# A change to a kernel

A Trainium2 kernel in raw Bass. Each change is traced through the code before it is run; then its result is given, and at the end why.

## The inputs

From the reference program:

~~~python
D_MODEL = 1024
BATCH = 1
SEQ = 1024
DEPTH = 2
DEC_BATCH = 8
DEC_SEQ = 4
PAST_LEN = 4096
PAGE_SIZE = 128
N_MIXERS = 2
N_ATTN_LAYERS = (DEPTH + 1) // 2
N_MLSTM_LAYERS = DEPTH // 2
N_META = 16
EPS = 1e-6
ATT_HEADS = 16
ATT_KV_HEADS = 4
ATT_GROUP = ATT_HEADS // ATT_KV_HEADS
ATT_HEAD_DIM = D_MODEL // ATT_HEADS
WINDOW = 128
ATT_BLOCK = 128
NUM_BUCKETS = 32
MAX_DISTANCE = 128
ML_HEADS = 4
ML_DK = (D_MODEL // 2) // ML_HEADS
ML_DV = D_MODEL // ML_HEADS
ML_CHUNK = 64
GATE_SOFTCAP = 15.0
D_FF = 4 * D_MODEL
kernel_name = "hybrid_swa_sink_mlstm_decoder_step"
~~~

The reference program's inputs, by name, type and shape:

~~~text
x_prompt: float32 [1, 1024, 1024]
x_sample: float32 [8, 4, 1024]
cache_k: float32 [1, 8, 128, 4, 64]
cache_v: float32 [1, 8, 128, 4, 64]
state_C: float32 [1, 8, 4, 128, 256]
state_n: float32 [1, 8, 4, 128]
state_m: float32 [1, 8, 4]
meta_tokens: float32 [16, 1024]
rel_table: float32 [32, 16]
norm_mix: float32 [2, 1024]
norm_mlp: float32 [2, 1024]
attn_w_qkv: float32 [1, 1024, 1536]
attn_q_norm: float32 [1, 64]
attn_k_norm: float32 [1, 64]
attn_sinks: float32 [1, 16]
attn_w_o: float32 [1, 1024, 1024]
mlstm_w_in: float32 [1, 1024, 3072]
mlstm_w_gate: float32 [1, 1024, 8]
mlstm_b_gate: float32 [1, 8]
mlstm_out_norm: float32 [1, 1024]
mlstm_w_out: float32 [1, 1024, 1024]
mlp_w_up: float32 [2, 1024, 4096]
mlp_w_down: float32 [2, 4096, 1024]
~~~

## The kernel

This version passes the check below. Parts that the changes do not touch are left out, as marked.

~~~python
from contextlib import ExitStack
import numpy as np
import concourse.bass as bass
from concourse import mybir
F32 = mybir.dt.float32
F32R = mybir.dt.float32r
ACT = mybir.ActivationFunctionType
ALU = mybir.AluOpType
AX = mybir.AxisListType.X
P = 128
D = 1024
KC = D // P
SEQ, META, NB, NS = 1024, 16, 8, 4
SAMPLE = NB * NS
BLK = 128
NBLK = SEQ // BLK
COL_S = SEQ
COL_M = SEQ + SAMPLE
T = SEQ + SAMPLE + META
TG = 358
TP = 3 * TG
TG1 = COL_M // 3
TILES = NBLK + 1
LAST = SAMPLE + META
EPS = 1e-6
QH, KH, HD, WIN = 16, 4, 64, 128
MH, DK, DV = 4, 128, 256
VH = DV + 1
FF = 4096
SLICES = 8
NEG = -1e30
CAP = 15.0
# ... lines 33 to 35 left out
U_IN = U_MLP0 + 8 * SLICES
# ... lines 37 to 40 left out
N_IN = N_MLP0 + 12 * SLICES
# ... lines 42 to 87 left out
def scan_constant():
    keep = np.ones((MH, TP), np.float32)
# ... lines 90 to 98 left out
CONST_COLS = _n
def build(nc, a, out, scratch):
    with ExitStack() as ctx:
        R0 = 16512
# ... lines 103 to 109 left out
        BUF = 4320
        RC = R4 + 4 * BUF
        def at(name, offset, shape, dt=F32):
            return nc.alloc_sbuf_tensor_at(name, shape, dt, offset=offset)
        x = at("x", R0, [P, KC, TP])
        x_tok = at("x_tok", R1, [P, TILES, D])
        h_hi = at("h_hi", R1, [P, KC, TP], F32R)
        h_lo = at("h_lo", R2, [P, KC, TP], F32R)
# ... lines 118 to 127 left out
        rstd = at("rstd", R4 + 2 * BUF, [P, 3, TG])
# ... lines 129 to 134 left out
        bias = at("bias", R0 + 8608 + 9216, [P, QH, 2 * BLK])
# ... lines 136 to 138 left out
        at_c = RC + (CONST_COLS * 4 + 31) // 32 * 32
        gains = at("gains", at_c, [P, 5, KC])
# ... lines 141 to 147 left out
        gain_of = (0, 2, 1, 3)
        ident = cst[:, slice(*CONST_AT["ident"])]
        ones = cst[:, slice(*CONST_AT["ones"])]
        head_ones = cst[:, slice(*CONST_AT["head_ones"])]
        ps = ctx.enter_context(nc.psum_tensor("ps", [P, 8, 512], F32))
        def grp(ap):
            return ap.rearrange("p (g n) -> p g n", g=3)
        def grp1(ap):
            return ap[:, 0:COL_M].rearrange("p (g n) -> p g n", g=3)
        def rstd1(rows=slice(0, P)):
            return grp1(rstd[rows, :, :].rearrange("p g n -> p (g n)"))
        def sem(name):
            return ctx.enter_context(nc.semaphore(name))
# ... lines 161 to 167 left out
        out_ready = sem("out_ready")
        out_free = sem("out_free")
        norm_sq, norm_acc, norm_summed = sem("norm_sq"), sem("norm_acc"), sem("norm_summed")
        norm_ln, norm_rstd = sem("norm_ln"), sem("norm_rstd")
        norm_hi, norm_lo = sem("norm_hi"), sem("norm_lo")
# ... lines 173 to 209 left out
        def out_banks(n):
            return 3 * (n % 2)
# ... lines 212 to 235 left out
        def pe_unit(pe, u, n, hi, lo, sides=None, first_norm=None, side_at=(2, 4, 6), w=TG):
            pe.wait_ge(w_lo_ready, u + 1)
            if n >= 2:
                pe.wait_ge(out_free, n - 1)
            for k in range(KC):
                if first_norm is not None:
                    pe.wait_ge(norm_lo, KC * first_norm + k + 1)
                if sides and k in side_at:
                    sides(side_at.index(k))
                last = chunk_mms(u % 4, k, 8, slice(0, P), out_banks(n), hi, lo, k, k == 0, k == KC - 1, w)
            last.then_inc(out_ready, 1)
        def norm_cols(m):
            return slice(0, COL_M if m == 3 else TP)
        def norm_act(act, m, f, x, h_hi):
            t = norm_cols(m)
            nc.scalar.activation(h_hi[:, f, t], x[:, f, t], ACT.Copy,
                                 scale=gains[:, gain_of[m], f:f + 1]).then_inc(norm_hi, 1)
# ... lines 253 to 268 left out
        def norm_pe(pe, m, g):
            pe.wait_ge(norm_acc, (KC - 1) * (m + 1))
            if g == 2:
                pe.wait_ge(norm_ln, 3 * m + 1)
            w = TG1 if m == 3 else TG
            nc.tensor.matmul(ps[:, 6 + g % 2, 0:w], ones, acc[:, g * w:g * w + w], start=True, stop=True
                             ).then_inc(norm_summed, 1)
        def norm_rstd_act(act, m):
            r, w = (rstd1(), TG1) if m == 3 else (rstd[:, :, :], TG)
            for g in range(3):
                act.wait_ge(norm_summed, 3 * m + g + 1)
                nc.scalar.activation(r[:, g, :], ps[:, 6 + g % 2, 0:w], ACT.Ln, scale=1.0 / D,
                                     bias=eps[:, 0:1]).then_inc(norm_ln, 1)
            act.wait_ge(norm_ln, 3 * m + 3)
            nc.scalar.activation(r, r, ACT.Exp, scale=-0.5).then_inc(norm_rstd, 1)
        def times_rstd(dst, n, scale=1.0, rows=slice(0, P), w=TG):
# ... lines 285 to 290 left out
        small = []
# ... lines 292 to 322 left out
        def take_x(eng, c, half):
            n = x_rows(c)
            eng.wait_ge(xt_ready, 2 * c + half + 1)
            src = ps[:, (2 * c + half) % 8, :].rearrange("p (f n) -> p f n", f=4)[:, :, 0:n]
            return x[:, 4 * half:4 * half + 4, c * P:c * P + n], src
        def load_qkv(sp, r):
            w = a["attn_w_qkv"][0].rearrange("(k p) n -> p k n", p=P)
            if r >= 2:
                gp, i = (r - 2) // 2, 2 * (r % 2)
                dst = raw_k8[:, r % 2, :, :].rearrange("p k (c g d) -> p k c g d", c=2, g=2)
# ... lines 333 to 355 left out
        def qkv_side_pe(pe, u, g):
# ... lines 357 to 368 left out
            else:
                pe.wait_ge(out_free, u + 1)
                src = vT[u]
# ... lines 372 to 385 left out
        def qkv_side_act(act, u):
            for g in range(3):
# ... lines 388 to 391 left out
                nc.scalar.activation(head_rstd[:, g, :], ps[:, side_bank(3 * u + g), 0:TG], ACT.Ln,
                                     scale=1.0 / HD, bias=eps[:, 0:1]).then_inc(qk_ln, 1)
# ... lines 394 to 414 left out
        def qkv_side_dve(dve, u):
            for g in range(3):
# ... lines 417 to 423 left out
                else:
# ... lines 425 to 428 left out
                    n, tiles = (P, 4) if g < 2 else (LAST, 1)
# ... lines 430 to 456 left out
        def caches_v(sp):
            for i in range(2):
                src = a["cache_k" if i == 0 else "cache_v"][0]
# ... lines 460 to 481 left out
        def line_src(base, dims):
            return bass.AP(scratch["line"].tensor, base, dims)
# ... lines 484 to 525 left out
        def att_scores_pe(pe, n):
# ... lines 527 to 530 left out
            for i in range(2):
                for par in range(2):
                    rows = slice(HD * par, HD * par + HD)
# ... lines 534 to 598 left out
        def att_softmax_dve(dve, n):
# ... lines 600 to 607 left out
            src = ps[0:nq, 2 * (n % 2):2 * (n % 2) + 2, :].rearrange("p b (i s) -> p (b i) s", i=2)
# ... lines 609 to 643 left out
        def att_pT_act(act, n):
# ... lines 645 to 650 left out
            src = ps[:, 4:6, :].rearrange("p b (i c s) -> p (b i) c s", i=2, c=2)
# ... lines 652 to 658 left out
        def o_views(n):
# ... lines 660 to 662 left out
            src = ps[:, 6 + n % 2, 0:2 * BLK].rearrange("p (i s) -> p i s", i=2)[:, :, 0:nq]
            return src, o_hi[:, c:c + 2, qc:qc + nq], o_lo[:, c:c + 2, qc:qc + nq]
        def att_o_dve(dve, n):
            src, hi, lo = o_views(n)
# ... lines 667 to 727 left out
        def spread_dve(dve):
# ... lines 729 to 733 left out
            for gp in range(2):
                for par in range(2):
                    g = 2 * gp + par
                    rows = slice(HD * par, HD * par + HD)
                    dst = q_big[rows, gp, :, 16 * g:16 * g + 16].rearrange("p b (c i) -> p b c i", i=NS)
                    src = q[rows, 4 * gp:4 * gp + 4, COL_S:COL_M].rearrange("p c (b i) -> p b c i", i=NS)
# ... lines 740 to 759 left out
        def sample_bias_pool(pool):
# ... lines 761 to 765 left out
            for b in range(NB):
                pool.wait_ge(sb_built, 2 + b)
                rows = slice(64 * (b % 2), 64 * (b % 2) + 64)
# ... lines 769 to 838 left out
        def sample_o(gp, par):
            rows = slice(HD * par, HD * par + HD)
            src = ps[rows, 6, 256 * gp:256 * gp + 256].rearrange("p (b h c i) -> p b h c i", b=NB, h=2, i=NS)
# ... lines 842 to 844 left out
        def sample_o_act(act):
            act.wait_ge(s_turns, 7)
            for k in range(4):
                src, hi, lo = sample_o(k % 2, k // 2)
                nc.scalar.activation(hi, src, ACT.Copy).then_inc(so_hi, 1)
        def sample_o_dve(dve):
            for k in range(4):
                src, hi, lo = sample_o(k % 2, k // 2)
                dve.wait_ge(so_hi, 2 * (k // 2) + 2)
                nc.vector.tensor_tensor(lo, src, hi.bitcast(F32), ALU.subtract).then_inc(so_lo, 1)
        def add_x_dve(dve, n, f, x, m):
            dve.wait_ge(out_ready, n + 1)
            view, w = (grp1, TG1) if m == 3 else (grp, TG)
            nc.vector.tensor_tensor(view(x[:, f, :]), view(x[:, f, :]), ps[:, out_banks(n):out_banks(n) + 3, 0:w],
                                    ALU.add).then_inc(out_free, 1)
# ... lines 860 to 876 left out
        def wo_pe(pe):
# ... lines 878 to 887 left out
            group_pe(pe, U_WO, N_WO, 2, o_hi, o_lo, TG).then_inc(out_ready, 1)
            group_pe(pe, U_WO + 1, N_WO + 1, 2, o_hi, o_lo, TG).then_inc(out_ready, 1)
            for c in range(2, KC):
                pe_unit(pe, U_WO + c, N_WO + c, o_hi, o_lo)
        def project_act(act, u0, n0, m, x, h_hi):
            for c in range(KC):
                split_hi_static(act, u0 + c + AHEAD)
                act.wait_ge(out_free, n0 + c + 1)
                norm_act(act, m, c, x, h_hi)
        def project_dve(dve, u0, n0, m, x, h_hi, h_lo):
# ... lines 898 to 904 left out
            dve.wait_ge(out_ready, n0 + KC)
            for c in range(KC):
                norm_lo_dve(dve, m, c, x, h_hi, h_lo)
        def mlp_slice_sp(sp, layer, u0, i):
# ... lines 909 to 911 left out
            for j in range(4):
                slot = (r0 + j) % 2
                sp.wait_ge(w_lo_ready, i * 8 + (2 * (r0 + j) - 2))
                if j < 2:
                    src = up[:, :, bass.ds(i * 512 + 256 * j, 256)]
                    sp.dma_start(raw_k8[:, slot, :, :], src).then_inc(raw_in[slot], 16)
                else:
                    src = down[:, bass.ds(i * 4, 4), 512 * (j - 2):512 * (j - 2) + 512]
                    sp.dma_start(raw_k4[:, slot, :, :], src).then_inc(raw_in[slot], 16)
# ... lines 921 to 936 left out
        def mlp_slice_act(act, layer, u0, n0, i, prefetch=8, norm=None):
            ups = 4 * SLICES * layer
            t, _, _ = mlp_cols(layer)
            for j in range(8):
                if j < prefetch:
                    mlp_split_hi(act, u0, n0, i, j)
                if j < 4:
                    act.wait_ge(out_free, i * 12 + (n0 + j + 1))
                    nc.scalar.activation(act_hi[:, j, t], relu[j % 2][:, t], ACT.Square).then_inc(up_done, 1)
                elif norm:
                    for o in (2 * j - 8, 2 * j - 7):
                        act.wait_ge(out_free, i * 12 + (n0 + 5 + o))
# ... lines 949 to 951 left out
        def mlp_slice_dve(dve, layer, u0, n0, i, x, prefetch=8, norm=None):
# ... lines 953 to 955 left out
            for j in range(8):
                if j < prefetch:
                    mlp_split_lo(dve, u0, i, j)
                if j < 4:
                    n = n0 + j
                    dve.wait_ge(out_ready, i * 12 + (n + 1))
                    nc.vector.scalar_tensor_tensor(out=view(relu[j % 2][:, :]),
                                                   in0=ps[:, out_banks(n):out_banks(n) + 3, 0:w], scalar=0.0,
                                                   in1=r, op0=ALU.max, op1=ALU.mult
                                                   ).then_inc(out_free, 1)
                    dve.wait_ge(out_free, i * 12 + (n + 1))
# ... lines 967 to 972 left out
                    nc.vector.tensor_tensor(act_lo[:, j, t], relu_sq[:, t], act_hi[:, j, t].bitcast(F32),
                                            ALU.subtract).then_inc(act_split, 1)
                else:
                    for o in (2 * j - 8, 2 * j - 7):
                        n = n0 + 4 + o
                        dve.wait_ge(out_ready, i * 12 + (n + 1))
                        dve.wait_ge(out_free, i * 12 + (n0 + o - 7))
                        nc.vector.tensor_tensor(view(x[:, o, :]), view(x[:, o, :]),
                                                ps[:, out_banks(n):out_banks(n) + 3, 0:w], ALU.add
                                                ).then_inc(out_free, 1)
# ... lines 983 to 989 left out
        def mlp_slice_pe(pe, layer, u0, n0, i, h_hi, h_lo):
            ups = 4 * SLICES * layer
            _, w, _ = mlp_cols(layer)
            for j in range(8):
# ... lines 994 to 996 left out
                for c in range(1 if j < 4 else 2):
                    o = j if j < 4 else 4 + 2 * (j - 4) + c
                    pe.wait_ge(out_free, i * 12 + (n0 + o - 1))
                    for k in range(deep):
# ... lines 1001 to 1004 left out
                        pass_hi(slot, k, deep, slice(P * c, P * c + P), out_banks(n0 + o), hi, k == 0, w)
                    for k in range(deep):
                        if o == 0:
                            pe.wait_ge(norm_lo, KC * (2 * layer + 1) + k + 1)
                        last = pass_lo(slot, k, deep, slice(P * c, P * c + P), out_banks(n0 + o), lo, k == deep - 1, w)
                    last.then_inc(out_ready, 1)
        ROWB = 4320
        at_g = at_s + 320 + 64
        t_i, t_f, b_row, jump, m_rel, m_abs, m_prev, keep = (
            at(nm, R0 + i * ROWB, [MH, TP]) for i, nm in enumerate(
                ["t_i", "t_f", "b_row", "jump", "m_rel", "m_abs", "m_prev", "keep"]))
# ... lines 1016 to 1023 stand in the diff
        qk = at("qk", R3, [P, KC, TP])
        v = at("v", R0, [P, TILES, MH, VH])
        og = at("og", R1, [P, KC, TP])
# ... lines 1027 to 1029 left out
        h_hi2 = at("h_hi2", R0, [P, KC, TP], F32R)
# ... lines 1031 to 1049 left out
        n_cols = at("n_cols", R0 + 34368 + 1536, [P, NB * MH + MH])
        colv = at("colv", at_c + 352, [P, TILES, 2 * MH])
        mlast = at("mlast", at_c + 352 + 288, [P, MH])
        wk0 = at("wk0", at_c + 352 + 320, [P, MH])
        a_sb = at("a_sb", at_c + 352 + 352, [P, 2, MH])
        yst = at("yst", at_c + 352 + 384, [P, 5, MH])
        sc = at("sc", at_c + 352 + 480, [P, 8])
        dec_s = at("dec_s", at_c + 352 + 512, [P, SAMPLE])
        w_s = at("w_s", at_c + 352 + 640, [P, MH, SAMPLE])
# ... lines 1059 to 1080 stand in the diff
         cup_ready, c_new) = (sem(s) for s in (
             "bc_free", "kT_ready", "st_ready", "dm_ready", "decay_ready", "sw_ready", "kts_ready", "qs_ready",
             "num_ready", "dd_step", "sq_ready", "z_ready", "ln_z", "r_ready", "ytok_ready", "yT_ready", "y_ready",
             "yhi_ready", "ylo_ready", "cup_ready", "c_new"))
# ... lines 1085 to 1092 left out
        def gates_pool(pool):
            pool.wait_ge(out_free, N_IN)
            pool.dma_start(scratch["x1"], x[:, :, :]).then_inc(x1_saved, 16)
            pool.wait_ge(x1_saved, 16)
            pool.wait_ge(norm_lo, 3 * KC)
            pool.wait_ge(norm_sq, 3 * KC)
            pool.wait_ge(out_ready, N_IN + 1)
            pool.dma_start(keep[:, :], a["keep"]).then_inc(keep_in, 16)
            pool.dma_start(m0[:, :], a["state_m"][0].rearrange("b h -> h b"),
# ... lines 1102 to 1128 stand in the diff
        def gates_dve(dve):
            dve.wait_ge(out_ready, N_IN + 1)
# ... lines 1131 to 1140 stand in the diff
                step[0] += 1
                ins.then_inc(gate_dve, 1)
                dve.wait_ge(gate_dve, step[0])
            dve.wait_ge(norm_summed, 9)
            do(nc.vector.memset(rows_u[:, :], 0.0))
            do(nc.vector.memset(rows_m[:, :], 0.0))
            dve.wait_ge(x1_saved, 16)
            do(nc.vector.memset(jump[:, :], 0.0))
            do(nc.vector.memset(m_prev[:, COL_M:T], 0.0))
            dve.wait_ge(keep_in, 32)
            dve.wait_ge(gate_act, 3)
            do(nc.vector.tensor_tensor_scan(b_row[:, 0:T], keep[:, 0:T], t_f[:, 0:T], 0.0, ALU.mult, ALU.subtract))
            u = rows_u[0:MH, 0:T]
            do(nc.vector.scalar_tensor_tensor(out=u, in0=t_i[:, 0:T], scalar=CAP, in1=b_row[:, 0:T],
                                              op0=ALU.mult, op1=ALU.subtract))
            do(nc.vector.tensor_copy(jump[:, BLK:SEQ:BLK], b_row[:, BLK - 1:SEQ - 1:BLK]))
            do(nc.vector.tensor_copy(jump[:, 0:1], b_row[:, T - 1:T]))
            do(nc.vector.memset(jump[:, COL_S:COL_M:NS], NEG))
            do(nc.vector.tensor_copy(u_s[:, :], rows_u[0:MH, COL_S:COL_M]))
            do(nc.vector.tensor_tensor(u_s[:, 0:SAMPLE:NS], u_s[:, 0:SAMPLE:NS], m0[:, :], ALU.max))
            do(nc.vector.tensor_tensor_scan(m_rel[:, COL_M:T], jump[:, COL_M:T], rows_u[0:MH, COL_M:T], 0.0,
                                            ALU.add, ALU.max))
            do(nc.vector.tensor_tensor_scan(m_rel[:, 0:SEQ], jump[:, 0:SEQ], rows_u[0:MH, 0:SEQ],
                                            m_rel[:, T - 1:T], ALU.add, ALU.max))
            do(nc.vector.tensor_tensor_scan(m_rel[:, COL_S:COL_M], jump[:, COL_S:COL_M], u_s[:, :], 0.0,
# ... lines 1166 to 1168 left out
            do(nc.vector.tensor_copy(m_prev[:, BLK:SEQ].rearrange("p (c n) -> p c n", n=BLK),
                                     m_abs[:, BLK - 1:SEQ - 1:BLK].unsqueeze(2).to_broadcast([MH, NBLK - 1, BLK])))
            do(nc.vector.tensor_copy(m_prev[:, COL_S:COL_M].rearrange("p (b n) -> p b n", n=NS),
                                     m0[:, :].unsqueeze(2).to_broadcast([MH, NB, NS])))
            do(nc.vector.tensor_tensor(m_prev[:, 0:T], m_prev[:, 0:T], m_rel[:, 0:T], ALU.subtract))
            do(nc.vector.tensor_scalar(rows_m[32:32 + MH, 0:T], m_rel[:, 0:T], -1.0, None, ALU.mult))
            return step[0]
        GATE_STEPS = 21
        def gates_act2(act):
# ... lines 1178 to 1183 stand in the diff
                           allow_slow_non_contiguous=True).then_inc(stored, 16)
            pool.dma_start(out[11][0].rearrange("b h -> h b"), m_abs[:, COL_S + NS - 1:COL_M:NS],
                           allow_slow_non_contiguous=True).then_inc(stored, 16)
        def rows_to_hbm(pool):
            pool.wait_ge(gate_act, 4)
            pool.dma_start(line_src(0, [[TP, MH], [1, T]]), rows_m[32:32 + MH, 0:T]).then_inc(rows_out, 16)
            pool.dma_start(line_src(MH * TP, [[TP, MH], [1, T]]), rows_m[64:64 + MH, 0:T]).then_inc(rows_out, 16)
            pool.dma_start(line_src(2 * MH * TP, [[TP, MH], [1, T]]), rows_u[0:MH, 0:T]).then_inc(rows_out, 16)
            pool.dma_start(line_src(3 * MH * TP, [[TP, MH], [1, T]]), rows_m[96:96 + MH, 0:T]).then_inc(rows_out, 16)
        def mlast_load(sp):
            sp.wait_ge(rows_out, 64)
            sp.wait_ge(out_ready, N_IN + 1)
# ... lines 1196 to 1202 stand in the diff
            sp.dma_start(sc[:, 1:2], line_src(3 * MH * TP + COL_S, cols), allow_slow_non_contiguous=True
                         ).then_inc(s_in, 16)
            sp.dma_start(dec_s[:, :], line_src(COL_S, [[TP, MH], [0, SAMPLE], [1, SAMPLE]])).then_inc(s_in, 16)
            sp.dma_start(w_s[:, :, :], line_src(MH * TP + COL_S, [[0, P], [TP, MH], [1, SAMPLE]])
                         ).then_inc(s_in, 16)
            sp.dma_start(n0_rows[:, :], a["state_n"][0].rearrange("b h k -> (b h) k")).then_inc(s_in, 16)
        def bc_load(pool, c):
            pool.wait_ge(out_ready, N_OUT - 1 if c == 1 else N_OUT)
            if c > 2:
                pool.wait_ge(bc_free, c - 2)
            pool.dma_start(bc[:, (c + 1) % 2, :, :], line_src(BLK * (c - 1), [[0, P], [TP, 2 * MH], [1, BLK]])
# ... lines 1214 to 1242 stand in the diff
                pe.wait_ge(v2_taken, 4 * ((s - 2) // 3) + ((s - 2) % 3 + 1 if (s - 2) % 3 < 2 else 4))
            pe.wait_ge(out_free, N_IN + 1 + 8 + vc + 1)
            for t in range(4 * g, min(4 * g + 4, TILES)):
                n = x_rows(t)
                last = nc.tensor.transpose(ps[0:n, side_bank(s), (t % 4) * P:(t % 4) * P + P],
                                           stage[:, t * P:t * P + n], ident)
            if g == 2:
                h32 = 32 * (vc // 2)
                last = nc.tensor.matmul(ps[h32:h32 + SAMPLE, side_bank(s), P:2 * P], stage[:, COL_S:COL_M], ident,
                                        start=True, stop=True)
            last.then_inc(vt2_ready, 1)
        def s_prep_pe(pe):
            pe.wait_ge(out_free, N_IN + 1 + 8)
# ... lines 1256 to 1268 left out
        def s_decay_act(act):
            act.wait_ge(s_masked, 1)
            nc.scalar.activation(dec_s[:, :], dec_s[:, :], ACT.Exp, bias=sc[:, 0:1]).then_inc(s_decay, 1)
        def s_prep_dve(dve):
# ... lines 1273 to 1275 left out
            nc.vector.tensor_copy(n_s[:, :], ps[:, 7, 256:256 + NB * MH])
            nc.vector.tensor_tensor(sw_s[:, :], ps[:, 7, P:P + SAMPLE], dec_s[:, :], ALU.mult).then_inc(s_prep, 1)
        def in_pe(pe):
            for c in range(24):
# ... lines 1280 to 1287 stand in the diff
        def in_side_dve(dve, vc):
            if vc == 0:
                dve.wait_ge(gate_act, 4)
                dve.wait_ge(stored, 16 * 2)
                nc.vector.memset(v[SAMPLE:64, NBLK, :, :], 0.0).then_inc(v_ones, 1)
                dve.wait_ge(v_ones, 1)
                nc.vector.memset(v_s[:, DV:VH], 1.0)
                nc.vector.memset(v[:, :, :, DV:VH], 1.0)
            for g in range(3):
                dve.wait_ge(vt2_ready, 3 * vc + g + 1)
                n, tiles = (P, 4) if g < 2 else (LAST, 1)
# ... lines 1299 to 1305 left out
        def in_act(act):
            for c in range(24):
# ... lines 1308 to 1318 left out
                if c >= 16:
                    act.wait_ge(out_free, N_IN + c + 2)
                    nc.scalar.activation(stage[:, 0:COL_M], stage[:, 0:COL_M], ACT.Sigmoid).then_inc(o_sig, 1)
        def in_dve(dve):
# ... lines 1323 to 1329 stand in the diff
                if c == 9:
                    s_prep_dve(dve)
                if 9 <= c < 17:
                    in_side_dve(dve, c - 9)
# ... lines 1334 to 1337 left out
                dve.wait_ge(out_ready, n + 1)
# ... lines 1339 to 1369 left out
        def og_load(sp):
            sp.wait_ge(out_ready, N_OUT)
# ... lines 1372 to 1378 left out
        def hview(bank, n, rows=P):
            return ps[0:rows, bank, 0:MH * n].rearrange("p (h n) -> p h n", h=MH)
        def keys_pe(pe, c):
            if c:
# ... lines 1383 to 1385 left out
                cs, n = slice(BLK * (c - 1), BLK * c), BLK
            else:
                pe.wait_ge(v2_taken, 32)
                cs, n = slice(COL_S, T), LAST
# ... lines 1390 to 1392 left out
        def scores_pe(pe, c):
            cs = slice(BLK * (c - 1), BLK * c)
# ... lines 1395 to 1407 left out
        def outputs_pe(pe, c):
            pe.wait_ge(qs_ready, c)
            if c == 1:
                pe.wait_ge(out_free, N_OUT)
# ... lines 1412 to 1424 left out
        def states_pe(pe, c):
            pe.wait_ge(kts_ready, c + 1)
            rows, t = (slice(SAMPLE, LAST), NBLK) if c == 0 else (slice(0, P), c - 1)
            if c == 0:
                pe.wait_ge(out_free, N_OUT - 1)
# ... lines 1430 to 1452 left out
        def dm_pool(pool, c):
            bc_wait(pool, c)
            if c == 1:
                pool.wait_ge(out_ready, N_OUT - 1)
# ... lines 1457 to 1460 left out
        def qs_pool(pool, c):
            bc_wait(pool, c)
            if c == 1:
                pool.wait_ge(out_ready, N_OUT)
# ... lines 1465 to 1488 left out
        def scores_dve(dve, c):
# ... lines 1490 to 1493 left out
            nc.vector.tensor_tensor(sw[:, :, :], hview(7, P), decay[:, :, :], ALU.mult).then_inc(sw_ready, 1)
        def keys_dve(dve, c):
            dve.wait_ge(kT_ready, c + 1)
            if c:
                dve.wait_ge(cup_ready, 4 * c)
                rows, wk = slice(0, P), decay[:, :, P - 1:P]
            else:
                dve.wait_ge(wk0_ready, 1)
                rows, wk = slice(SAMPLE, LAST), wk0[SAMPLE:LAST, :].unsqueeze(2)
            n = rows.stop - rows.start
            nc.vector.tensor_tensor(kts[rows, :, :], ps[rows, 6, :].rearrange("p (h n) -> p h n", h=MH),
                                    wk.to_broadcast([n, MH, P]), ALU.mult).then_inc(kts_ready, 1)
        def states_dve(dve, c, heads=range(MH)):
            if c:
                dve.wait_ge(bc_free, c)
            for h in heads:
# ... lines 1510 to 1512 left out
                else:
                    dve.wait_ge(c_new, 4 * c - 3 + h)
                    ins = nc.vector.scalar_tensor_tensor(out=cst_[:, h, :], in0=cst_[:, h, :],
                                                         scalar=a_sb[:, c % 2, h:h + 1],
                                                         in1=ps[:, state_bank(c, h), 0:VH],
                                                         op0=ALU.mult, op1=ALU.add)
                ins.then_inc(c_new, 1)
# ... lines 1520 to 1526 stand in the diff
                                    ).then_inc(dd_step, 1)
            dve.wait_ge(dd_step, c)
            nc.vector.scalar_tensor_tensor(out=yst[:, 3, :], in0=yst[:, 1, :], scalar=EPS, in1=yst[:, 2, :],
                                           op0=ALU.mult, op1=ALU.add).then_inc(z_ready, 1)
        OG_FOR = {1: (0, 2), 2: (1,), 5: (3,)}
        def y_gate_dve(dve, c):
# ... lines 1533 to 1537 left out
            nc.vector.tensor_tensor(y_g[:, :, :], ps[:, 2:4, :].rearrange("p b (f n) -> p (b f) n", f=4),
                                    og[:, :, BLK * (c - 1):BLK * c], ALU.mult).then_inc(y_ready, 1)
        def y_lo_dve(dve, c):
            cs = slice(BLK * (c - 1), BLK * c)
# ... lines 1542 to 1544 left out
        def chunks_dve(dve):
# ... lines 1546 to 1548 left out
            for c in range(1, TILES):
# ... lines 1550 to 1557 left out
                if c < NBLK:
                    keys_dve(dve, c + 1)
                else:
                    dve.wait_ge(c_new, 4 * TILES)
                    nc.vector.tensor_copy(n_cols[:, NB * MH:].unsqueeze(2), cst_[:, :, DV:VH])
                    s_root_dve(dve)
                y_gate_dve(dve, c)
# ... lines 1565 to 1571 stand in the diff
                                            bias=colv[SAMPLE:LAST, NBLK, h:h + 1])
            last.then_inc(wk0_ready, 1)
        def decay_act(act, c):
            act.wait_ge(dm_ready, c)
# ... lines 1576 to 1590 left out
        def root_act(act, c):
# ... lines 1592 to 1594 left out
            nc.scalar.activation(yst[:, 4, :], yst[:, 3, :], ACT.Exp, scale=-0.5).then_inc(r_ready, 1)
# ... lines 1596 to 1600 left out
        def y_hi_act(act, c):
            act.wait_ge(y_ready, c)
            nc.scalar.activation(y_hi[:, :, BLK * (c - 1):BLK * c], y_g[:, :, :], ACT.Copy).then_inc(yhi_ready, 1)
# ... lines 1604 to 1628 left out
        def s_num_pe(pe):
            pe.wait_ge(sw_ready, NBLK)
# ... lines 1631 to 1643 left out
        def s_out_act(act):
# ... lines 1645 to 1650 left out
            nc.scalar.activation(sc[:, 6:7], sc[:, 5:6], ACT.Exp, scale=-0.5).then_inc(s_r, 1)
            act.wait_ge(s_r, 1)
            nc.scalar.activation(y_s[:, :], ps[:, 7, 0:DV], ACT.Copy, scale=sc[:, 6:7]).then_inc(s_y, 1)
        def s_root_dve(dve):
# ... lines 1655 to 1658 left out
            nc.vector.scalar_tensor_tensor(out=sc[:, 5:6], in0=sc[:, 4:5], scalar=EPS, in1=sc[:, 3:4],
                                           op0=ALU.mult, op1=ALU.add).then_inc(s_z, 1)
# ... lines 1661 to 1676 left out
        def s_hi_act(act):
            act.wait_ge(s_gated, 1)
            nc.scalar.activation(y_hi[:, :, SC], y_gs[:, :, :], ACT.Copy).then_inc(s_hi, 1)
# ... lines 1680 to 1696 left out
        def update_dve(dve, i):
# ... lines 1698 to 1706 left out
            nc.vector.tensor_copy(n_cols[:, MH * b:MH * b + MH].unsqueeze(2), c0b[:, :, DV:VH]).then_inc(sm_n, 1)
# ... lines 1708 to 1717 left out
        def x2_load(sp):
            sp.wait_ge(ylo_ready, NBLK)
# ... lines 1720 to 1722 left out
        def n_pe(pe):
            pe.wait_ge(sm_n, NB)
            nc.tensor.transpose(ps[0:NB * MH + MH, 6, 0:P], n_cols[:, :], ident).then_inc(n_t, 1)
# ... lines 1726 to 1735 left out
        def out_pe(pe):
# ... lines 1737 to 1741 left out
            pe.wait_ge(y_ready, NBLK)
            first_out_pe(pe, 0)
            pe.wait_ge(ylo_ready, NBLK)
            pe.wait_ge(s_lo, 1)
            first_out_pe(pe, 2).then_inc(out_ready, 1)
            for c in range(1, KC):
                sides, at_k = None, (2, 4, 6)
                if c < 5:
                    sides = lambda g, c=c: update_pe(pe, 2 * (c - 1) + g // 2, g % 2)
                    at_k = (1, 3, 5, 7)
                if c == 6:
                    sides = lambda g: n_pe(pe) if g == 0 else None
                pe_unit(pe, U_OUT + c, N_OUT + c, y_hi, y_lo, sides, side_at=at_k, w=TG1)
        def out_dve(dve):
# ... lines 1756 to 1768 left out
            dve.wait_ge(out_ready, N_OUT + KC)
# ... lines 1770 to 1772 left out
        def out_act(act):
            for c in range(KC + 1):
                if c < KC:
                    split_hi_static(act, U_OUT + c + AHEAD)
                for f in NORM3_AT[c]:
                    act.wait_ge(out_free, N_OUT + f + 1)
# ... lines 1779 to 1787 left out
        def y_pe(pe):
            pe.wait_ge(out_free, N_MLP1 + 12 * SLICES)
# ... lines 1790 to 1819 left out
        def _(sp):
# ... lines 1821 to 1839 left out
                mlp_slice_sp(sp, 0, U_MLP0, i)
            for r in range(U_IN // 2, U_MLP1 // 2):
                sp.wait_ge(w_lo_ready, 2 * r - 2)
                if r < U_OUT // 2:
# ... lines 1844 to 1849 stand in the diff
                if r == U_OUT // 2 + 1:
                    og_load(sp)
                    c0_load(sp)
                    x2_load(sp)
# ... lines 1854 to 1866 left out
        def _(pool):
            nc.gpsimd.memset(rel_ext[BUCKETS:BUCKETS + 1, :], 1.0).then_inc(rel_one, 1)
            bias_pool(pool)
            for n in range(NG):
                att_scale_pool(pool, n)
# ... lines 1872 to 1877 stand in the diff
            chunks_pool(pool)
            kb_pool(pool)
            n_store(pool)
            pool.wait_ge(stored, 16 * 2)
        @block.scalar
        def _(act):
# ... lines 1884 to 1888 left out
            for dst, src in small:
                act.dma_start(dst, src, allow_slow_non_contiguous=True).then_inc(const_in, 16)
            for c in range(TILES):
                o, i = take_x(act, c, 0)
                nc.scalar.activation(o, i, ACT.Copy).then_inc(x_by_act, 1)
# ... lines 1894 to 1896 left out
            for f in range(KC):
                norm_act(act, 0, f, x, h_hi)
# ... lines 1899 to 1901 left out
            att_act(act)
            sample_exp_act(act)
            sample_copy_act(act)
# ... lines 1905 to 1914 stand in the diff
            norm_rstd_act(act, 2)
            in_act(act)
            act.preload_act_table_set("natural_log_exp_and_others")
# ... lines 1918 to 1924 left out
            for i in range(0, 2 * TILES, 2):
                o, src = y_take(act, i)
                nc.scalar.activation(o, src, ACT.Copy).then_inc(y_act, 1)
        @block.vector
        def _(dve):
# ... lines 1930 to 1948 left out
            dve.wait_ge(const_in, 16 * len(small))
            nc.vector.tensor_scalar(nsinks[:, :], sinks[:, :], -1.0, None, ALU.mult)
            nc.vector.tensor_scalar(s_sink[:, 1:2], s_sink[:, 0:1], -1.0, None, ALU.mult)
            nc.vector.tensor_scalar(qk_gain[:, 0:1], qk_gain[:, 0:1], HD ** -0.5, None, ALU.mult)
            nc.vector.tensor_scalar(bg15[:, :], bgate[:, :], 1.0 / CAP, None, ALU.mult)
            qkv_dve(dve)
            att_dve(dve)
# ... lines 1956 to 1968 stand in the diff
            mlp_slice_dve(dve, 0, U_MLP0, N_MLP0, SLICES - 1, x, norm=(2, x, h_hi, h_lo))
            gates_dve(dve)
            in_dve(dve)
# ... lines 1972 to 1978 left out
            for i in range(1, 2 * TILES, 2):
                o, src = y_take(dve, i)
                nc.vector.tensor_copy(o, src).then_inc(y_dve, 1)
        @block.tensor
        def _(pe):
# ... lines 1984 to 2038 left out
~~~

## The check

Each version is built for the chip and then run in the instruction-level simulator with its race detector on. The run must end, and the outputs must be finite and agree with the reference within bounds. A version can fail by a data race, a semaphore race, a deadlock, NaN or inf, wrong values, a read of memory that it has not written, or a refusal by the build. The simulator fills memory that was never written with NaN and refuses most reads of bytes that still belong to an earlier tile. The race detector takes semaphore waits and drains, with what follows from them, as order. Queue order serves between TensorE's matmuls and transposes, except in the row-tile case below; on another engine it does not order a compute instruction's write after an earlier compute instruction's read, whatever the distance. It also counts as data races, when nothing orders them, two engines on one PSUM bank and 32-partition quadrant, reads included; two matmuls from different row tiles of one tiling mode into one bank and quadrant; and two Pool instructions in which different Q7 cores both read or both write the same 16 partitions, the cores being counted from each operand's start partition. A wait on an engine's compute instruction covers its earlier compute instructions. Most reads of SBUF or PSUM bytes last written under another tensor's name are refused, padding included.

## Change 1, to the kernel above

~~~diff
--- before.py
+++ after.py
@@ -1016,8 +1016,7 @@
         u_s = at("u_s", R0 + 8 * ROWB, [MH, SAMPLE])
         m0 = at("m0", R0 + 8 * ROWB + 128, [MH, NB])
         wg_raw = at("wg_raw", at_g + 96, [P, KC, 2 * MH])
-        wg_hi = at("wg_hi", R0 + 34368, [P, KC, 64 + MH], F32R)
-        wg_lo = at("wg_lo", at_c + 352, [P, KC, 64 + MH], F32R)
+        t_if = at("t_if", R0, [2 * MH, TP])
         rows_u = at("rows_u", R4, [P, TP])
         rows_m = at("rows_m", R4 + BUF, [P, TP])
         stage = at("stage", R4 + 3 * BUF, [P, TP])
@@ -1059,22 +1058,21 @@
         v_s = at("v_s", at_c + 352 + 1152, [P, VH])
         k_s = at("k_s", at_c + 352 + 2208, [P, P])
         n_s = at("n_s", at_c + 160, [P, NB * MH])
-        bgate = at("bgate", at_g, [MH, 2])
-        bg15 = at("bg15", at_g + 32, [MH, 2])
+        bgate = at("bgate", at_g, [2 * MH, 1])
+        bg15 = at("bg15", at_g + 32, [2 * MH, 1])
         causal = cst[:, slice(*CONST_AT["causal"])]
         own_causal = cst[:, slice(*CONST_AT["own_causal"])]
-        small += [(bgate[:, :], a["mlstm_b_gate"][0].rearrange("(g h) -> h g", g=2)),
+        small += [(bgate[:, :], a["mlstm_b_gate"].rearrange("l g -> g l")),
                   (wg_raw[:, :, :], a["mlstm_w_gate"][0].rearrange("(k p) n -> p k n", p=P))]
-        wg_cols = [(slice(0, MH), slice(0, MH)), (slice(64, 64 + MH), slice(MH, 2 * MH))]
-        wg_zero, wg_split_hi, wg_split = sem("wg_zero"), sem("wg_split_hi"), sem("wg_split")
+        wg_gained, f_moved = sem("wg_gained"), sem("f_moved")
         keep_in, gate_dve, gate_act = sem("keep_in"), sem("gate_dve"), sem("gate_act")
         vt2_ready, v2_taken, og_done, og_out = (sem(s) for s in
             ("vt2_ready", "v2_taken", "og_done", "og_out"))
         og_in = [sem(f"og_in{i}") for i in range(5)]
         o_sig = sem("o_sig")
         v_ones = sem("v_ones")
-        cols_mm, cols_ready, rows_out, mlast_in, wk0_ready = (sem(s) for s in (
-            "cols_mm", "cols_ready", "rows_out", "mlast_in", "wk0_ready"))
+        cols_in, cols_ready, rows_out, mlast_in, wk0_ready = (sem(s) for s in (
+            "cols_in", "cols_ready", "rows_out", "mlast_in", "wk0_ready"))
         bc_in = [sem("bc_in0"), sem("bc_in1")]
         (bc_free, kT_ready, st_ready, dm_ready, decay_ready, sw_ready, kts_ready, qs_ready, num_ready, dd_step,
          sq_ready, z_ready, ln_z, r_ready, ytok_ready, yT_ready, y_ready, yhi_ready, ylo_ready,
@@ -1102,27 +1100,22 @@
                            allow_slow_non_contiguous=True).then_inc(keep_in, 16)
         def gates_pe(pe):
             n = N_IN
-            pe.wait_ge(wg_split, 1)
-            pe.wait_ge(out_free, n - 1)
+            pe.wait_ge(wg_gained, 1)
             for k in range(KC):
-                pe.wait_ge(norm_lo, 2 * KC + k + 1)
-                if k in (4, 5, 6):
-                    norm_pe(pe, 2, k - 4)
+                pe.wait_ge(out_free, n if k == KC - 1 else n - 1)
                 for g in range(3):
-                    o = ps[0:64 + MH, out_banks(n) + g, 0:TG]
-                    c = slice(g * TG, g * TG + TG)
-                    nc.tensor.matmul(o, wg_hi[:, k, :], h_hi[:, k, c], start=k == 0, stop=False)
-                    nc.tensor.matmul(o, wg_hi[:, k, :], h_lo[:, k, c], start=False, stop=False)
-                    last = nc.tensor.matmul(o, wg_lo[:, k, :], h_hi[:, k, c], start=False, stop=k == KC - 1)
+                    last = nc.tensor.matmul(ps[32 * g:32 * g + 2 * MH, out_banks(n), 0:TG], wg_raw[:, k, :],
+                                            x[:, k, g * TG:g * TG + TG], start=k == 0, stop=k == KC - 1)
             last.then_inc(out_ready, 1)
+            for g in range(3):
+                norm_pe(pe, 2, g)
         def gates_act1(act):
             act.wait_ge(gate_dve, 1)
             act.wait_ge(out_free, N_IN + 1)
-            for i, t in enumerate((t_i, t_f)):
-                last = nc.scalar.activation(t[:, :], t[:, :], ACT.Tanh, scale=1.0 / CAP, bias=bg15[:, i:i + 1])
-            last.then_inc(gate_act, 1)
+            nc.scalar.activation(t_if[:, :], t_if[:, :], ACT.Tanh, scale=1.0 / CAP, bias=bg15[:, 0:1]
+                                 ).then_inc(gate_act, 1)
             act.preload_act_table_set("natural_log_exp_and_others")
-            act.wait_ge(gate_act, 1)
+            act.wait_ge(f_moved, 16)
             nc.scalar.activation(t_f[:, :], t_f[:, :], ACT.Exp, scale=-CAP).then_inc(gate_act, 1)
             act.wait_ge(gate_act, 2)
             nc.scalar.activation(t_f[:, :], t_f[:, :], ACT.Ln, bias=1.0).then_inc(gate_act, 1)
@@ -1131,10 +1124,13 @@
             dve.wait_ge(norm_rstd, 3)
             dve.wait_ge(x1_saved, 16)
             dve.wait_ge(norm_sq, 3 * KC)
-            nc.vector.tensor_tensor(grp(t_i[:, :]), ps[0:MH, out_banks(N_IN):out_banks(N_IN) + 3, 0:TG],
-                                    rstd[0:MH, :, :], ALU.mult).then_inc(gate_dve, 1)
-            nc.vector.tensor_tensor(grp(t_f[:, :]), ps[64:64 + MH, out_banks(N_IN):out_banks(N_IN) + 3, 0:TG],
-                                    rstd[64:64 + MH, :, :], ALU.mult).then_inc(out_free, 1)
+            for g in range(3):
+                rows = slice(32 * g, 32 * g + 2 * MH)
+                last = nc.vector.tensor_tensor(t_if[:, g * TG:g * TG + TG], ps[rows, out_banks(N_IN), 0:TG],
+                                               rstd[rows, g, :], ALU.mult)
+                if g == 0:
+                    last.then_inc(gate_dve, 1)
+            last.then_inc(out_free, 1)
         def gates_dve2(dve):
             step = [1]
             def do(ins):
@@ -1178,6 +1174,9 @@
             act.wait_ge(gate_dve, GATE_STEPS)
             nc.scalar.activation(rows_m[64:64 + MH, 0:T], m_prev[:, 0:T], ACT.Exp)
             nc.scalar.activation(rows_m[96:96 + MH, 0:T], m_abs[:, 0:T], ACT.Exp, scale=-1.0).then_inc(gate_act, 1)
+        def f_rows_pool(pool):
+            pool.wait_ge(gate_act, 1)
+            pool.dma_start(t_f[:, :], t_if[MH:2 * MH, :]).then_inc(f_moved, 16)
         def gates_out(pool):
             pool.wait_ge(gate_dve, GATE_STEPS)
             pool.dma_start(out[8][0].rearrange("b h -> h b"), m_abs[:, SEQ - 1:SEQ],
@@ -1196,7 +1195,8 @@
             sp.dma_start(mlast[SAMPLE:LAST, :].unsqueeze(2), line_src(T - 1, [[0, META], [TP, MH], [1, 1]]),
                          allow_slow_non_contiguous=True).then_inc(mlast_in, 16)
         def s_loads(sp):
-            sp.wait_ge(cols_mm, 1)
+            sp.wait_ge(rows_out, 64)
+            sp.wait_ge(out_ready, N_IN + 1)
             cols = [[TP, MH], [1, SAMPLE], [1, 1]]
             sp.dma_start(sc[:, 0:1], line_src(2 * MH * TP + COL_S, cols), allow_slow_non_contiguous=True
                          ).then_inc(s_in, 16)
@@ -1214,29 +1214,19 @@
                          ).then_inc(bc_in[(c + 1) % 2], 16)
         def bc_wait(eng, c):
             eng.wait_ge(bc_in[(c + 1) % 2], 16 * ((c + 1) // 2))
-        def cols_pe(pe):
-            pe.wait_ge(gate_act, 4)
-            for t in range(TILES):
+        def cols_load(sp, tiles):
+            sp.wait_ge(rows_out, 64)
+            sp.wait_ge(out_ready, N_IN + 1)
+            for t in tiles:
                 n = x_rows(t)
-                cs = slice(t * P, t * P + n)
-                o = ps[0:n, 6, 2 * MH * t:2 * MH * t + 2 * MH]
-                nc.tensor.matmul(o[:, 0:MH], rows_u[0:64, cs], ident[0:64, 0:MH], start=True, stop=True)
-                last = nc.tensor.matmul(o[:, MH:2 * MH], rows_m[:, cs], ident[:, 96:96 + MH], start=True, stop=True)
-            last.then_inc(cols_mm, 1)
+                sp.dma_start(colv[0:n, t, :].unsqueeze(2), line_src(2 * MH * TP + t * P, [[1, n], [TP, 2 * MH], [1, 1]]),
+                             allow_slow_non_contiguous=True).then_inc(cols_in, 16)
         def cols_dve(dve):
-            dve.wait_ge(cols_mm, 1)
-            for n, t0, t1 in ((P, 0, NBLK), (LAST, NBLK, TILES)):
-                last = nc.vector.tensor_copy(
-                    colv[0:n, t0:t1, :],
-                    ps[0:n, 6, 2 * MH * t0:2 * MH * t1].rearrange("p (t k) -> p t k", k=2 * MH))
-            last.then_inc(cols_ready, 1)
-            dve.wait_ge(cols_ready, 1)
+            dve.wait_ge(cols_in, 16 * TILES)
             floor2 = colv[:, 0:NBLK, MH:2 * MH]
             nc.vector.tensor_tensor(floor2, floor2, floor2, ALU.mult).then_inc(cols_ready, 1)
         def in_side_pe(pe, vc, g):
             s = 3 * vc + g
-            if s == 0:
-                pe.wait_ge(cols_ready, 1)
             if s == 1:
                 pe.wait_ge(s_prep, 1)
             if s >= 2:
@@ -1280,8 +1270,6 @@
                 sides = (lambda g, c=c: in_side_pe(pe, c - 9, g)) if 9 <= c < 17 else None
                 if c == 23:
                     sides = lambda g: first_keys_pe(pe, g)
-                if c == 5:
-                    cols_pe(pe)
                 if c == 8:
                     sides = lambda g: s_prep_pe(pe) if g == 2 else None
                 pe_unit(pe, U_IN + c, N_IN + 1 + c, h_hi, h_lo, sides, w=TG if c < 16 else TG1)
@@ -1323,7 +1311,7 @@
             for c in range(24):
                 n = N_IN + 1 + c
                 split_lo_static(dve, U_IN + c + AHEAD)
-                if c == 6:
+                if c == 20:
                     cols_dve(dve)
                 if c == 7:
                     s_mask_dve(dve)
@@ -1520,7 +1508,7 @@
         def root_dve(dve, c):
             dve.wait_ge(sq_ready, c)
             if c == 1:
-                dve.wait_ge(cols_ready, 2)
+                dve.wait_ge(cols_ready, 1)
             else:
                 dve.wait_ge(ytok_ready, c - 1)
             nc.vector.tensor_tensor(yst[:, 1, :], yst[:, 0, :], colv[:, c - 1, MH:2 * MH], ALU.max
@@ -1565,7 +1553,7 @@
                 y_lo_dve(dve, c)
             s_gate_dve(dve)
         def wk0_act(act):
-            act.wait_ge(cols_ready, 1)
+            act.wait_ge(cols_in, 16 * TILES)
             act.wait_ge(mlast_in, 16)
             for h in range(MH):
                 last = nc.scalar.activation(wk0[SAMPLE:LAST, h:h + 1], mlast[SAMPLE:LAST, h:h + 1], ACT.Exp,
@@ -1844,6 +1832,8 @@
                     load_cols(sp, a["mlstm_w_in"][0], r, 256 * (r - U_IN // 2))
                 else:
                     load_cols(sp, a["mlstm_w_out"][0], r, 256 * (r - U_OUT // 2))
+                if 5 <= r - U_IN // 2 < 8:
+                    cols_load(sp, range(3 * (r - U_IN // 2 - 5), 3 * (r - U_IN // 2 - 5) + 3))
                 if r == U_IN // 2 + 4:
                     mlast_load(sp)
                     s_loads(sp)
@@ -1872,6 +1862,7 @@
                 if n == BUILD_AT:
                     sample_bias_pool(pool)
             gates_pool(pool)
+            f_rows_pool(pool)
             gates_out(pool)
             rows_to_hbm(pool)
             og_pool(pool)
@@ -1905,10 +1896,6 @@
             sample_o_act(act)
             project_act(act, U_WO, N_WO, 1, x, h_hi)
             norm_rstd_act(act, 1)
-            act.wait_ge(wg_zero, 1)
-            for dst, src in wg_cols:
-                last = nc.scalar.activation(wg_hi[:, :, dst], wg_raw[:, :, src], ACT.Copy)
-            last.then_inc(wg_split_hi, 1)
             with act.Fori(0, SLICES - 1) as i:
                 mlp_slice_act(act, 0, U_MLP0, N_MLP0, i)
             mlp_slice_act(act, 0, U_MLP0, N_MLP0, SLICES - 1, norm=(2, x, h_hi))
@@ -1956,13 +1943,9 @@
             sample_copy_dve(dve)
             sample_o_dve(dve)
             project_dve(dve, U_WO, N_WO, 1, x, h_hi, h_lo)
-            nc.vector.memset(wg_hi[:, :, :].bitcast(F32), 0.0)
-            nc.vector.memset(wg_lo[:, :, :].bitcast(F32), 0.0).then_inc(wg_zero, 1)
-            dve.wait_ge(wg_split_hi, 1)
-            for dst, src in wg_cols:
-                last = nc.vector.tensor_tensor(wg_lo[:, :, dst], wg_raw[:, :, src], wg_hi[:, :, dst].bitcast(F32),
-                                               ALU.subtract)
-            last.then_inc(wg_split, 1)
+            nc.vector.tensor_tensor(wg_raw[:, :, :], wg_raw[:, :, :],
+                                    gains[:, gain_of[2], :].unsqueeze(2).to_broadcast([P, KC, 2 * MH]), ALU.mult
+                                    ).then_inc(wg_gained, 1)
             dve.wait_ge(norm_rstd, 2)
             with dve.Fori(0, SLICES - 1) as i:
                 mlp_slice_dve(dve, 0, U_MLP0, N_MLP0, i, x)
~~~

### Trace

1. The hunks, in order.
 - Hunk 1 drops `wg_hi`/`wg_lo` and adds `t_if` at R0, [8, TP].
 - Hunk 2 makes `bgate`/`bg15` [8, 1] and swaps semaphores: `wg_gained`, `f_moved` and `cols_in` come in; `wg_*` and `cols_mm` go.
 - Hunk 3 has `gates_pe` multiply `wg_raw` by `x` into one bank at partitions 0, 32 and 64, with `norm_pe` afterwards. `gates_act1` does one Tanh on `t_if`.
 - Hunk 4 has `gates_dve` write `t_if` in three pieces.
 - Hunk 5 adds `f_rows_pool`, a DMA from `t_if[4:8]` to `t_f`.
 - Hunks 6 to 9 and the later `sp` hunk replace the PE transpose into `colv` by DMAs from the line scratch. `cols_dve` moves to c == 20.
 - The remaining hunks change the `cols_ready` counts, drop the ACT/DVE weight split, scale `wg_raw` by the gains, and call `f_rows_pool`.

2. Hunk 2, the bias. `[0].rearrange("(g h) -> h g")` gave a [4, 2] view. `a["mlstm_b_gate"].rearrange("l g -> g l")` with one mLSTM layer gives [8, 1]: input gates in rows 0 to 3, forget gates in rows 4 to 7. `bg15` is scaled on DVE after `const_in`. Tanh uses `bg15[:, 0:1]` on 8 partitions. The row order matches the columns of `wg_raw`, so the values agree.

3. Weight scaling. `gains[:, gain_of[2], :]` is gain row 1, [P, 8], broadcast to [P, 8, 8], the shape of `wg_raw`. x times gain times W equals x times (gain times W), so moving the gain is sound. PE waits `wg_gained` 1. The write-in-place is element by element, with both SBUF inputs starting at partition 0. This closes.

4. `gates_pe`, k = 0, 3, 7. Let n = N_IN. Is x final when read? The last slice's add for o = 7 is unit n-1, so column 6 is done at `out_free` n-1 and column 7 at n. The code waits n-1 for k up to 6 and n for k = 7. The output bank was last used by unit n-2, freed at n-1. Each g writes rows 32g to 32g+7 and 358 columns. `start` at k = 0 clears a different quadrant per g, so the three groups do not clear each other. K is 128 in all of them, so they are not different row tiles. The operands are F32 on both sides. No fault here.

5. The waits removed with that loop: `norm_lo` 2*KC+k+1. Does anything else order `in_pe`'s reads of `h_lo`, or the DVE write to R0 after DVE's reads of x? `norm_pe` waits `norm_acc` 21 on PE before `in_pe`, and `gates_dve` waits `norm_rstd` 3, which descends from it. A wait on a compute instruction covers earlier compute ones on its engine. The body of `norm_lo_dve` and the accumulation order are left out; no fault is shown by the printed lines.

6. Deadlock question for `norm_pe` at g = 2. It waits `norm_ln` 7, which ACT gives after `norm_summed` 7 from g = 0. PE has issued that already, so the chain moves. DVE's `gates_dve` needs `norm_rstd` 3 and `out_ready` N_IN+1, both reachable.

7. `gates_dve`. Each g reads PSUM rows 32g to 32g+7 and `rstd` on the same rows, and writes `t_if` at partitions 0 to 7. There is one PSUM input and one SBUF input. `gate_dve` gets 1 at g = 0, and `out_free` comes at g = 2. `step=[1]` still fits. ACT waits both, so Tanh sees all three pieces. x at R0 is no longer read by PE because `out_ready` N_IN+1 follows the last matmul, and by the save because of `x1_saved`.

8. Forget gates. `f_rows_pool` waits `gate_act` 1 and writes `t_f` at R0+4320 by DMA, adding 16. ACT waits `f_moved` 16 before Exp on `t_f`. The bytes of `t_f` are then written under the name `t_f`. The DMA moves partitions 4 to 7 to 0 to 3 through dim 0, as it should. This closes.

9. Input gates. Who writes `t_i`? Before, `gates_dve` wrote `t_i[:, :]` and Tanh wrote it again. Both lines are removed. The list still makes `t_i` with `at(nm, R0 + i * ROWB, [MH, TP])`, i = 0, at R0: the same bytes as `t_if[0:4]`, but another tensor. `gates_dve2`, unchanged, runs `scalar_tensor_tensor(out=u, in0=t_i[:, 0:T], scalar=CAP, ...)`. The numbers there would be the right ones, tanh of the input gates. Yet those bytes were last written by Tanh to `t_if`. The check refuses most reads of bytes last written under another tensor's name.

10. Could a line close step 9? A copy `t_i <- t_if`, or a rebinding of `t_i` to a slice of `t_if`, would. Hunk 1 shows lines 1016 to 1023 whole and has neither. The new Pool DMA moves only rows 4 to 7, to `t_f`. `gates_dve2` is printed from its start up to this read, and no instruction there writes `t_i`. The read happens on every schedule.

11. `colv`. Lines 2 and 3 of the scratch are `rows_u` and `rows_m[96:100]`, so `[TP, 2 * MH]` from 2*MH*TP gives u then exp(-m), the old order. The rounds r-U_IN//2 = 5, 6, 7 load tiles 0-2, 3-5, 6-8: nine DMAs, `cols_in` 144 = 16*9. `cols_dve` and `wk0_act` wait for all 144. `root_dve` now waits `cols_ready` 1, which is the squaring. `s_loads` replaces `cols_mm` with `rows_out` 64 and `out_ready`. Counts agree. These all come after the read of step 9.

12. Weighing. The matmul placement, waits, bias and column loads hold on the printed lines. The read of `t_i`, whose bytes belong to `t_if`, is certain and comes before any output of the mLSTM layer. The forecast is a refused read in `gates_dve2`.

Verdict before the run: it reads memory that it has not written, or goes out of bounds (chance of passing: 10 in 100).

### Result

The version failed with a data race.

~~~text
RaceCondition: Single-core race (core 0)
READ(h_lo_52) without proper synchronization with prior op WRITE(h_lo_52) which is DVE instruction #872, but this READ is only synchronized with DVE instructions through #871.
Prior Instruction I-3319 : DVE TensorScalarPtr wait:S[norm_hi]>=24 out=[dt.float32r@h_lo_52_set+7518:[[8592, 128], [1, 1074]]] in=[dt.float32@x_49_set+7518:[[8592, 128], [1, 1074]], dt.float32@gains_77_set+15:[[40, 128], [1, 1]], dt.float32@h_hi_51_set+7518:[[8592, 128], [1, 1074]]] op0=AluOpType.mult reverse0=False op1=AluOpType.subtract reverse1=False apply_transpose=False is_tensor_scalar_addr=False is_scalar_tensor_tensor=True is_tensor_tensor_scan=False negate_second_output=False  update:S[norm_lo]++1
Current Instruction I-7734 :  PE Matmult out=[dt.float32@ps_set+1536:[[4096, 128], [1, 358]]] in=[dt.float32r@h_lo_52_set+7518:[[8592, 128], [1, 358]], dt.float32r@w_hi_56_set+896:[[4096, 128], [1, 128]]] start_tensor_calc=False stop_tensor_calc=False tile_size=(128, 128) tile_position=(0, 0) 
~~~

## Trying a fix

The message's current line is PE I-7734, an `in_pe` matmul reading column 7 of `h_lo` (offset 7518 = 7 * 1074). Its prior line is DVE #872, the last norm-2 `norm_lo` write; PE is ordered only through #871. The old `gates_pe` waited `norm_lo` up to 2 * KC + 8 = 24. Change 1 removed that wait, and `norm_acc` 21 likely ends at #871. Step 5 therefore cleared the removal wrongly. A repair can supply counts 17 to 24 before the matching reads. `pe_unit` has `first_norm` for this, and later units follow in PE order, so the raw-x gate product stays free of the wait. Separately, as step 9 found, `gates_dve2` reads `t_i`, whose bytes are last written as `t_if`; it should read `t_if[0:MH]`.

~~~diff
--- before.py
+++ after.py
@@ -1148,5 +1148,5 @@
             do(nc.vector.tensor_tensor_scan(b_row[:, 0:T], keep[:, 0:T], t_f[:, 0:T], 0.0, ALU.mult, ALU.subtract))
             u = rows_u[0:MH, 0:T]
-            do(nc.vector.scalar_tensor_tensor(out=u, in0=t_i[:, 0:T], scalar=CAP, in1=b_row[:, 0:T],
+            do(nc.vector.scalar_tensor_tensor(out=u, in0=t_if[0:MH, 0:T], scalar=CAP, in1=b_row[:, 0:T],
                                               op0=ALU.mult, op1=ALU.subtract))
             do(nc.vector.tensor_copy(jump[:, BLK:SEQ:BLK], b_row[:, BLK - 1:SEQ - 1:BLK]))
@@ -1273,5 +1273,6 @@
                 if c == 8:
                     sides = lambda g: s_prep_pe(pe) if g == 2 else None
-                pe_unit(pe, U_IN + c, N_IN + 1 + c, h_hi, h_lo, sides, w=TG if c < 16 else TG1)
+                pe_unit(pe, U_IN + c, N_IN + 1 + c, h_hi, h_lo, sides, first_norm=2 if c == 0 else None,
+                        w=TG if c < 16 else TG1)
         def in_side_dve(dve, vc):
             if vc == 0:
~~~

Unit c = 0 waits `norm_lo` 17 to 24 before its eight columns, so DVE #872 is ordered before the reported read. DVE raises these counts before `gates_dve`, so no cycle arises. The `t_if[0:MH]` read keeps the written name and values, and `gate_act` 3 already orders it after Tanh. What remains is a hidden ordering fault in left-out lines, or a fault in the new `colv` loads or the row move; passing is more likely than not. Chance of passing: 77 in 100.

The patched version passed the check.

The run confirms that PE's `norm_lo` waits close the race; the patched version was not run on a chip. The patch cures the fault: unit c = 0 now waits, before each column k, for the count that the write of that column of `h_lo` raises. A `norm_lo` 24 wait at the end of `gates_pe` would also serve. That `norm_acc` 21 ends at #871 was a guess at left-out lines. The `t_i` hunk was not tested alone, so its need is not proven.

## Why change 1 failed

The check takes semaphore waits, with what follows from them, as order, and a wait on a compute instruction covers that instruction and earlier compute ones on its engine, but not later ones. Before the change, the waits in `gates_pe` also protected the later `in_pe` reads, through PE's own order. Change 1 removed them, and by the message the waits left to PE reach only DVE #871, one short of the write of column 7. The Trainium skill's architecture overview says engines run in parallel and synchronize only through semaphores, so a chip could read stale `h_lo`. How often a chip's timing would hide this was not measured.

The trace in hindsight. Step 5 went wrong. It asked the right question about the removed `norm_lo` waits, but named nothing that reaches the last of those writes on PE. Its "`gates_dve` waits `norm_rstd` 3" is a wait on DVE: it bears on the write to R0, which the step also asked about, and does not order the first `in_pe` unit. In `pe_unit`, the first `in_pe` unit has only `w_lo_ready` and `out_free` N_IN to wait for; `gates_dve` brings `out_free` to N_IN + 1, which the next unit is the first to await. The step also let `norm_acc` 21 stand for the last `norm_lo`, unchecked, and the message shows that it does not reach it. The gap could have been suspected, since the `first_norm` branch was printed and the call did not pass it. Step 12's claim that the waits hold is therefore false.

Steps 9 and 10 named a read of `t_i` under a stale name. By the check's rule it stands, but the first run stopped at the race and the patched version reads `t_if[0:MH, 0:T]`, so that fault was never run. The forecast's error was to miss the race, whose read PE reaches without waiting for the later gate steps.

To carry over. When a change moves or removes the first consumer that carried a wait, list the next consumer on the same engine and check that the waits which that engine has passed by then, with what follows from them, reach the increment of each write that it reads; a wait that only another engine makes does not count unless this engine waits for something that comes after it.
